# A change to a kernel

A Trainium2 kernel in raw Bass. Each change is traced through the code before it is run; then its result is given, and at the end why.

## The inputs

From the reference program:

~~~python
D_MODEL = 1024
BATCH = 1
SEQ = 256
DEPTH = 2
GRID_W = 64
CTX_LEN = 256
N_EVEN = (DEPTH + 1) // 2
N_ODD = DEPTH // 2
D_FF = 4 * D_MODEL
N_MOD = 6
EPS = 1e-6
F32 = jnp.float32
MLA_HEADS = 8
MLA_NOPE = 64
MLA_ROPE = 32
MLA_V = 64
MLA_QK = MLA_NOPE + MLA_ROPE
MLA_Q_RANK = 3 * D_MODEL // 8
MLA_KV_RANK = D_MODEL // 4
ROPE_THETA = 10000.0
Q_BLOCK = 128
GLA_HEADS = 4
GLA_DK = 64
GLA_DV = 128
GLA_GATE_RANK = 16
GLA_GATE_NORM = 16.0
GLA_CHUNK = 64
GDN_HEADS = 8
GDN_DK = 64
GDN_DV = 128
GDN_CONV = 3
GDN_CHUNK = 64
EVEN_SPLITS = (MLA_Q_RANK, MLA_KV_RANK, MLA_ROPE,
               GLA_HEADS * GLA_DK, GLA_HEADS * GLA_DK, GLA_HEADS * GLA_DV, GLA_HEADS * GLA_DV,
               2 * GLA_GATE_RANK)
EVEN_IN = 2240
MIX_WIDTH = MLA_HEADS * MLA_V + GLA_HEADS * GLA_DV
GDN_QKV = 2 * GDN_HEADS * GDN_DK + GDN_HEADS * GDN_DV
ODD_SPLITS = (GDN_QKV, GDN_HEADS * GDN_DV, 2 * GDN_HEADS, 2 * GDN_HEADS)
ODD_IN = 3104
GDN_WIDTH = GDN_HEADS * GDN_DV
ATT_HEADS = 8
def setup_inputs(seed=0):
    out = dict(first_inputs(seed))
    for name, value in second_inputs(seed + 1).items():
        if name != "x":
            out[name + "_2"] = value
    return out
def setup_inputs(seed=0):
    import zlib
    import numpy as np
    out = dict(_drawn_inputs(seed))
    spreads = {}
    factors = {'mla_q_norm': 8.0,
     'mla_kv_norm': 5.23,
     'gla_gate_bias': 3.865,
     'gla_o_norm': 3.458,
     'gdn_o_norm': 2.942,
     'conv_b_2': 25.657,
     'b_igate_2': 64.0,
     'attn_out_norm_2': 8.026,
     'mlstm_out_norm_2': 14.235}
    for name, (base, spread) in spreads.items():
        noise = np.random.default_rng([zlib.crc32(name.encode()), seed]).standard_normal(out[name].shape)
        drawn = base * np.exp(spread * noise) if base else spread * noise
        out[name] = jnp.asarray(drawn.astype(out[name].dtype))
    for name, factor in factors.items():
        out[name] = (out[name] * factor).astype(out[name].dtype)
    return out
~~~

## The kernel

This version passes the check below. Parts that the changes do not touch are left out, as marked.

~~~python
import math
from contextlib import ExitStack
import numpy as np
import concourse.bass as bass
from concourse import mybir
F32 = mybir.dt.float32
F32R = mybir.dt.float32r
I32 = mybir.dt.int32
U32 = mybir.dt.uint32
ALU = mybir.AluOpType
ACT = mybir.ActivationFunctionType
AX = mybir.AxisListType
ds = bass.ds
P = 128
D = 1024
KD = D // P
TL = 256
TC = 256
TA = TL + TC
EPS = 1e-6
PANEL = 2048
PC = PANEL // KD
# ... lines 23 to 33 left out
D_FF = 4096
# ... lines 35 to 50 left out
    early = [
        ("gla_f", P), ("gla_b", P), ("kpe_swap", P), ("chunk_start", TA),
        ("mla_q", TL), ("mla_qc", 1), ("kr_cos", TL), ("kr_sin", TL), ("gate_up", 4 * P), ("gate_bias", 4),
    ]
    late = [("rot", P), ("lev_f", LEVELS * 64), ("lev_b", LEVELS * 64), ("eye64", 64), ("causal", 2 * TL), ("invf", 1)]
    out, dram, shared = {}, 0, sum(w for _, w in common)
# ... lines 57 to 67 left out
    mlp = [PANEL] * (2 * D_FF // PC)
# ... lines 69 to 91 left out
    rot = np.zeros((P, P))
# ... lines 93 to 131 left out
        at, _, width = SMALL[name]
# ... lines 133 to 224 left out
        self.sem, self.n = sem, 0
    def then(self, eng, ins):
        self.n += 1
        ins.then_inc(self.sem, 1)
        eng.wait_ge(self.sem, self.n)
class Program:
    def __init__(self, nc, ctx, panels, rows, conditions, small, xin, pos, out):
        self.nc, self.ctx = nc, ctx
        self.suffix = ""
        self.panels, self.rows, self.conditions = panels, rows, conditions
# ... lines 235 to 241 left out
        self.xT = self.sb("x_features", [P, KD, TA])
# ... lines 243 to 248 left out
        self.dve_chain = Chain(self.sem("vector_step"))
# ... lines 250 to 255 stand in the diff
        self.split_next = {"act": 0, "dve": 0}
        self.block = None
# ... lines 258 to 260 left out
    def sb(self, name, shape, dt=F32, ctx=None):
        return (ctx or self.ctx).enter_context(self.nc.sbuf_tensor(name + self.suffix, shape, dt))
    def sem(self, name):
        return self.nc.alloc_semaphore(name=name + self.suffix)
    def c(self, name):
        _, at, width = SMALL[name]
        return self.cst[:, at:at + width]
    def take(self, count, sem, per_panel, first=0):
# ... lines 269 to 297 left out
    def split_upto(self, which, eng, m):
        while self.split_next[which] <= m:
            (self.split_act if which == "act" else self.split_dve)(eng, self.split_next[which])
            self.split_next[which] += 1
    def presplit(self, count=2):
        @self.block.scalar
        def _(act):
            self.split_upto("act", act, self.m + count - 1)
        @self.block.vector
        def _(dve):
            self.split_upto("dve", dve, self.m + count - 1)
# ... lines 309 to 321 left out
        def _(sp):
            n = self.streamed
            while n < RAW:
                sp.dma_start(self.raw[:, n, :], self.panels[n, :, :]).then_inc(self.landed[n], 16)
                n += 1
            turns = (total - n) // RAW
            with sp.Fori(0, turns) as q:
                for s in range(n, n + RAW):
                    sp.wait_ge(self.w_split, q * (2 * RAW) + 2 * (s - RAW + 1))
                    sp.dma_start(self.raw[:, s % RAW, :],
                                 self.panels[ds(q * RAW + s, 1), :, :].rearrange("a p n -> p (a n)")
                                 ).then_inc(self.landed[s % RAW], 16)
            for n in range(n + turns * RAW, total):
                sp.wait_ge(self.w_split, 2 * (n - RAW + 1))
                sp.dma_start(self.raw[:, n % RAW, :], self.panels[n, :, :]).then_inc(self.landed[n % RAW], 16)
        self.streamed = total
    def silu(self, name, source, cond, loads=True):
        landed, ready = self.sem(f"{name}_landed"), self.sem(f"{name}_ready")
# ... lines 340 to 344 left out
            def _(act):
                load(act)
# ... lines 347 to 359 left out
        silu, done, out = self.sem(f"{name}_condition_ready"), self.sem(f"{name}_products"), self.sem(f"{name}_ready")
# ... lines 361 to 367 left out
            def _(act):
                for w in ready:
                    act.wait_ge(*w)
                nc.scalar.activation(cols[:].rearrange("p v k -> p (v k)"), self.c("cond"), ACT.Silu).then_inc(silu, 1)
        def finish():
            @self.block.tensor
            def _(pe):
                pe.wait_ge(silu, 1)
                for g in range(FIRST // GROUP):
                    pe.wait_ge(landed[g], 16)
                    for k in range(KD):
                        last = nc.tensor.matmul(self.ps[:, bank, 2 * g:2 * g + 2], buf[:, 2 * g, k * P:(k + 1) * P],
                                                cols[:, 0:2, k], start=(k == 0), stop=(k == KD - 1))
                last.then_inc(done, 1)
        def row_products(dve, groups):
            for g in groups:
                if g == 0:
                    for w in rows_ready:
                        dve.wait_ge(*w)
                dve.wait_ge(landed[g], 16)
                row = buf[:, 2 * g + 1, :]
                for v in range(2):
                    if 2 * g + v:
                        dve.wait_ge(dots, 2 * g + v)
                    nc.vector.scalar_tensor_tensor(
                        row if v else self.scratch[:], row, 1.0, self.cond[v][:], ALU.mult, ALU.mult,
                        accum_out=mod[:, 2 * g + 1, v:v + 1]).then_inc(dots, 1)
# ... lines 395 to 409 left out
        done = self.sem(f"{name}_row_products")
# ... lines 411 to 413 left out
        def _(pool):
            for w in free:
                pool.wait_ge(*w)
            for i, (at, _, _, _, _) in enumerate(rows):
                if i >= nb:
                    pool.wait_ge(done, products[i - nb])
                pool.dma_start(buffers[i % nb], self.rows[at, :, :]).then_inc(landed[i % nb], 16)
# ... lines 421 to 443 left out
    def rstd(self, tmp, name, src, src_ready, groups, n, dim, matrix, bank=0, squares=None,
# ... lines 445 to 452 left out
        sq_ready, summed, root_ready, ready = (
            self.sem(f"{name}_{s}") for s in ("squares_ready", "summed", "root_ready", "rstd_ready"))
        nbanks = (g + per_bank - 1) // per_bank
        sums = self.ps[:, bank:bank + nbanks, :].rearrange("p b n -> p (b n)")[:, 0:g * n]\
            .rearrange("p (g n) -> p g n", n=n)
        @self.block.scalar
        def _(act):
            for b in range(nb):
# ... lines 461 to 466 left out
                nc.scalar.activation(squares[:, b, :], src[:, b, :], ACT.Square).then_inc(sq_ready, 1)
# ... lines 468 to 471 left out
            nc.scalar.activation(root[:], sums, first, bias=self.c("eps"), scale=1.0 / dim).then_inc(root_ready, 1)
# ... lines 473 to 476 left out
        def _(pe):
            for i, blocks in enumerate(groups):
                for b in blocks:
                    pe.wait_ge(sq_ready, b + 1)
                    last = nc.tensor.matmul(sums[:, i, :], matrix, squares[:, b, :],
                                            start=(b == blocks[0]), stop=(b == blocks[-1]))
            last.then_inc(summed, 1)
        @self.block.vector
        def _(dve):
            if meanwhile is not None:
                meanwhile(dve, sq_ready)
            if g == 1:
# ... lines 489 to 494 stand in the diff
        h_ready, ready = self.sem(f"{name}_high_ready"), self.sem(f"{name}_split_ready")
        @self.block.scalar
        def _(act):
            for k in range(nb):
                act.wait_ge(a_ready, k + 1 if counts is None else counts[k])
                nc.scalar.activation(high[:, k, :], a[:, k, :], ACT.Copy).then_inc(h_ready, 1)
        @self.block.vector
        def _(dve):
            for k in range(nb):
                dve.wait_ge(h_ready, k + 1)
                nc.vector.tensor_tensor(low[:, k, :], a[:, k, :], high[:, k, :].bitcast(F32),
                                        ALU.subtract).then_inc(ready, 1)
        return [(ready, nb)]
    def norm_modulate(self, name, weight, mod, nv, shift, scale, n, high, low, ready, bank=0, work=None,
                      scaled_x=None, split_first=2):
        nc = self.nc
        self.presplit(split_first)
        with ExitStack() as tmp:
            x = self.xT[:, :, 0:n]
            gain = self.sb(f"{name}_gain", [P, KD, nv], ctx=tmp)
            scaled, normed, high_ready, split = (self.sem(f"{name}_{s}") for s in (
# ... lines 516 to 535 left out
            def _(dve):
                for w in r_ready:
                    dve.wait_ge(*w)
                for step in range(KD + 1):
                    k = step
                    if k < KD:
                        dve.wait_ge(scaled, k + 1)
                        nc.vector.tensor_tensor(t[:, k, :], t[:, k, :], r[:, 0, :],
                                                ALU.mult).then_inc(normed, 1)
                    k = step - 1
                    if k >= 0:
# ... lines 547 to 551 left out
                        last.then_inc(split, 1)
            @self.block.scalar
            def _(act):
                for k in range(KD):
                    act.wait_ge(normed, k + 1)
                    for v in range(nv):
                        last = nc.scalar.activation(part(high, k, v), part(t, k, v), ACT.Identity,
                                                    bias=mod[:, shift + k, v:v + 1])
                    last.then_inc(high_ready, 1)
        self.presplit(2)
        return [(split, KD)]
    def modulate(self, name, weight, mod, nv, shift, scale, n, high, low, r, r_ready, t, mod_step=None, early=False,
                 meanwhile=None):
        nc, half = self.nc, n // nv
        x = self.xT[:, :, 0:n]
# ... lines 567 to 573 stand in the diff
            def _(dve):
                def gains():
                    if mod_step is not None:
                        mod_step(dve)
                    nc.vector.scalar_tensor_tensor(gain[:], mod[:, scale:scale + KD, 0:nv], 1.0,
                                                   spread(weight, 2, nv), ALU.add, ALU.mult).then_inc(gain_ready, 1)
# ... lines 580 to 586 stand in the diff
                def low_part(k):
                    dve.wait_ge(high_ready, k + 1)
                    nc.vector.tensor_tensor(low[:, k, :], t[:, k, :], high[:, k, :].bitcast(F32),
                                            ALU.subtract).then_inc(split, 1)
                if not early:
# ... lines 592 to 594 left out
                if early:
# ... lines 596 to 598 left out
                    meanwhile(dve)
                    self.split_upto("dve", dve, self.m + 1)
                    dve.wait_ge(normed, KD)
                    gains()
                lag = 1 if early else 2
                for step in range(KD + lag):
# ... lines 605 to 612 stand in the diff
            def _(act):
                if early:
                    self.split_upto("act", act, self.m + 1)
                act.wait_ge(gain_ready, 1)
                for step in range(KD + 1):
# ... lines 618 to 632 stand in the diff
               banks=(0, 1, 2, 3), after=(), beside=None, rising=False, prior=None, info=None, carry=True, first_out=None):
        nc, nb = self.nc, len(banks)
        done = self.sem(f"{name}_products")
        out = {e: self.sem(f"{name}_out_{e}") for e in sorted(set(engines))}
        ms = self.take(panels, done, per_panel)
        self.ends[ms[-1]] = (done, nblocks)
# ... lines 639 to 647 left out
        def _(pe):
            for w in x_ready if not rising else []:
                pe.wait_ge(*w)
            for q in range(nblocks):
# ... lines 652 to 662 left out
                product(q, m, self.ps[:, banks[q % nb], :]).then_inc(done, 1)
# ... lines 664 to 683 left out
        def _(act):
            take_out("act", act)
        @self.block.vector
        def _(dve):
            take_out("dve", dve)
        return [(out[e], sum(w == e for w in who)) for e in out]
    def features(self, high, low, n, nk, offset, order=None):
# ... lines 691 to 722 left out
    def feed_forward(self, name, chunks, gated, n, high, low, a_ready, y, y_free, beside=None):
# ... lines 724 to 728 left out
        sums = self.ps[:, 4:8, :].rearrange("p b (o n) -> p (b o) n", n=n) if keep else None
        up_done, down_done, r_ready, h_ready, hh_ready, hid_ready, y_ready = (
# ... lines 731 to 739 left out
        for kind, c, u in kinds:
            if kind == "up":
                m_of[kind, c, u] = self.take(1, up_done, 1, c * ups + u)[0]
# ... lines 743 to 748 stand in the diff
        hh = self.sb(f"{name}_hidden_h", [P, per, 2, n], F32R, ctx=tmp)
        hl = self.sb(f"{name}_hidden_l", [P, per, 2, n], F32R, ctx=tmp)
        ps = self.ps
        def pe_up(pe, cs, q=None):
            c = cs if q is None else q * per + cs
            for u in range(ups):
# ... lines 755 to 758 left out
                for b in range(2):
                    if cs == 0 and u == 0 and b == 0:
                        self.operand_wait = lambda k: pe.wait_ge(a_ready[0][0], k + 1)
# ... lines 762 to 767 left out
        def open_sums(pe):
            zero, any_rows = self.c("causal")[0:1, TL:TL + P], self.cst[0:1, 0:512]
            for b in (5, 6, 7, 4):
                if b == 4:
                    pe.wait_ge(a_ready[0][0], 1)
                nc.tensor.matmul(ps[:, b, :], zero, any_rows, start=True, stop=False)
        def pe_down_kept(pe, cs, q=None):
# ... lines 775 to 778 left out
            for o in range(KD):
                last = self.product3(sums[:, o, :],
                                     lambda k: self.wh[:, m % 2, k * D + o * P:k * D + (o + 1) * P],
# ... lines 782 to 787 stand in the diff
            m = m_of["down", cs, 0]
            self.wait_split(pe, m, q)
            pe.wait_ge(hid_ready, c + 1)
            for g in range(4):
                if cs > 0 or g >= 2:
                    pe.wait_ge(y_ready, c * 4 + (g - 1))
# ... lines 794 to 798 left out
                last.then_inc(down_done, 1)
        def act_up(act, cs, q=None):
# ... lines 801 to 805 left out
        def act_high(act, cs, q=None):
            c = cs if q is None else q * per + cs
            act.wait_ge(h_ready, c + 1)
            if cs >= per:
                act.wait_ge(down_done, c * signals + signals * (1 - per))
            nc.scalar.activation(hh[:, cs % per], hid[:], ACT.Copy).then_inc(hh_ready, 1)
        def dve_up(dve, cs, q=None):
# ... lines 813 to 822 left out
        def dve_low(dve, cs, q=None):
# ... lines 824 to 827 left out
        def dve_add(dve, cs, q=None, groups=range(4)):
# ... lines 829 to 849 left out
        def step(which, up, high_or_low, add, rows=lambda eng, point: None):
# ... lines 851 to 872 left out
        def _(pe):
            if keep:
                open_sums(pe)
            pe_up(pe, 0)
            def body(pe, cs, q):
                pe_up(pe, cs + 1, q)
                pe_down(pe, cs, q)
            turn(body, pe)
            pe_down(pe, chunks - 1)
        @self.block.scalar
        def _(act):
            self.split_upto("act", act, first + ups)
            act_up(act, 0)
            act_high(act, 0)
            turn(step("act", act_up, act_high, None), act)
            self.split_next["act"] = last_m + 1
        @self.block.vector
        def _(dve):
# ... lines 891 to 898 left out
            else:
                body = step("dve", dve_up, dve_low, add, beside)
                for c in range(chunks - 1):
                    body(dve, c, None)
            if not keep:
                dve_add(dve, chunks - 1)
# ... lines 905 to 919 stand in the diff
                        x, y[:, k, v * half:(v + 1) * half], mod[:, gate + k, v:v + 1], x, ALU.mult, ALU.add)
                last.then_inc(ready, 1)
        return [(ready, KD)]
# ... lines 923 to 927 left out
    high = pr.sb(f"{name}_h", [P, KD, n], F32R, ctx=scope)
    low = pr.sb(f"{name}_l", [P, KD, n], F32R, ctx=scope)
    h_ready, l_ready = pr.sem(f"{name}_high_ready"), pr.sem(f"{name}_split_ready")
    @pr.block.scalar
    def _(act):
        for k in range(KD):
            for w in ready(k) if callable(ready) else ready if k == 0 else []:
                act.wait_ge(*w)
            nc.scalar.activation(high[:, k, :], a[:, k, :], ACT.Copy).then_inc(h_ready, 1)
    @pr.block.vector
    def _(dve):
        for k in range(KD):
            dve.wait_ge(h_ready, k + 1)
            nc.vector.tensor_tensor(low[:, k, :], a[:, k, :], high[:, k, :].bitcast(F32),
                                    ALU.subtract).then_inc(l_ready, 1)
    return high, low, [(l_ready, KD)]
def spread(ap, axis, n):
    shape = list(ap.shape)
    shape.insert(axis, n)
    return ap.unsqueeze(axis).broadcast_to(shape)
def even_mixer(pr, mod, scope, norm_w, x_ready, beside, rest, first_steps, silu_c):
    nc, ps, c, ch = pr.nc, pr.ps, pr.c, pr.dve_chain
    N, H = TA, MLA_HEADS
# ... lines 951 to 965 left out
    high, low = placed("even_h", [P, KD, N], 26, F32R), placed("even_l", [P, KD, N], 34, F32R)
# ... lines 967 to 984 left out
    squares = [y[:, 0:2, :], y[:, 2:4, :]]
    rstd = [y[:, 4:6, :], y[:, 6:8, :]]
# ... lines 987 to 1099 left out
        update = lambda n: ps[:, 6 + n % 2, (n // 2) * P:(n // 2 + 1) * P]
# ... lines 1101 to 1128 left out
    def outputs_out(eng, b):
        eng.wait_ge(o_done, b + 1)
        nc.scalar.activation(gla[:, 2 * b:2 * b + 2, :], pair_banks, ACT.Copy).then_inc(o_out, 1)
        nc.scalar.activation(squares[b], pair_banks, ACT.Square).then_inc(o_squared, 1)
# ... lines 1133 to 1137 left out
            last = nc.tensor.matmul(ps[:, 6 + r, :], c("ones"), squares[b][:, r, :], start=True, stop=True)
        last.then_inc(o_summed, 1)
    def roots(eng, b):
        eng.wait_ge(o_summed, b + 1)
        nc.scalar.activation(rstd[b], pair_banks, ACT.Ln, bias=c("eps"), scale=1.0 / GLA_DV).then_inc(o_log, 1)
        eng.wait_ge(o_log, b + 1)
        nc.scalar.activation(rstd[b], rstd[b], ACT.Exp, scale=-0.5).then_inc(o_r, 1)
# ... lines 1145 to 1152 left out
    in_info, v_info, uq_info, uk_info, uv_info = ({} for _ in range(5))
    begin, finish, row_products, add_bias = first_steps
# ... lines 1155 to 1161 stand in the diff
    tmp.close()
    def log_root(eng, r, bank, dim, summed, log, ready):
# ... lines 1164 to 1188 left out
                last = nc.tensor.matmul(ps[:, 4, :], c("ones"), y[:, k, :], start=(k == 0), stop=(k == 2))
# ... lines 1190 to 1193 left out
                last = nc.tensor.matmul(ps[:, 5, :], c("ones"), y[:, 5 + k, :], start=(k == 0), stop=(k == 1))
# ... lines 1195 to 1285 left out
    def _(pool):
        pool.wait_ge(uv_info["done"], 4)
        for d in range(2):
            nc.gpsimd.memset(flat(att_gla[d]), 0.0).then_inc(zeroed[d], 1)
# ... lines 1290 to 1414 left out
    def _(dve):
# ... lines 1416 to 1419 left out
        def scale(i):
# ... lines 1421 to 1425 left out
            nc.vector.tensor_tensor(att[:, i, :].rearrange("p (h n) -> p h n", n=MV),
                                    ps[:, 4 + i // 2, :].rearrange("p (h n) -> p h n", n=MV),
                                    spread(inv[:, group], 2, MV), ALU.mult).then_inc(a_scaled, 1)
# ... lines 1429 to 1456 left out
        for n, k in enumerate((4, 5, 0, 1, 2, 3, 6, 7)):
            dve.wait_ge(y_high, n + 1)
# ... lines 1459 to 1465 stand in the diff
    y = pr.sb("odd_y", [P, H, TL], ctx=scope)
# ... lines 1467 to 1471 left out
    v_tok = pr.sb("odd_v_tok", [P, 4, 1024], ctx=inner)
    ab = pr.sb("odd_ab", [P, 4, 32], ctx=inner)
    pre_scope = ExitStack()
    pre = pr.sb("odd_conv", [P, 8, N], ctx=pre_scope)
# ... lines 1476 to 1483 stand in the diff
                        beside=lambda which, eng, p: beside(which, eng, 2))
    ab_ready = pr.linear("odd_ab_in", 1, 4, 4, pr.tokens(high, low, 4, 32, KD),
                         pr.copy_out(lambda q: ab[:, q, :]), [], prior=g_info, info=ab_info,
                         beside=lambda which, eng, p: beside(which, eng, 2))
    def conv_out(first):
        def evac(q, which, eng, bank):
            tap = lambda n: c("gdn_conv")[:, n * 16 + first + q:n * 16 + first + q + 1]
            src = bank[:, 0:N].rearrange("p (s t) -> p s t", s=2)
# ... lines 1492 to 1500 left out
    def silu_of(act, info, blocks, signal):
        for q in blocks:
            act.wait_ge(*info["taken"][q])
            nc.scalar.activation(pre[:, q, :], pre[:, q, :], ACT.Silu).then_inc(signal, 1)
# ... lines 1505 to 1528 left out
    pr.linear("odd_v", 4, 2, 8, pr.features(high, low, N, KD, tall_offset), conv_out(8),
              [], engines=("dve",), prior=ab_info, info=v_info, beside=beside_v)
    pr.linear("odd_qk", 4, 2, 8, pr.features(high, low, N, KD, tall_offset), conv_out(0),
              [], engines=("dve",), prior=v_info, info=qk_info, beside=beside_qk, carry=False)
    tmp_a.close()
# ... lines 1534 to 1539 stand in the diff
        r, _, r_ready = pr.rstd(t, "odd_k", pre[:, 4:8, :], [(qk_act, 8)], [[0], [1], [2], [3]], N, 1, c("block64"))
        @pr.block.vector
        def _(dve):
            for w in r_ready:
                dve.wait_ge(*w)
            nc.vector.tensor_tensor(kT[:], pre[:, 4:8, :], r[:], ALU.mult).then_inc(normed, 1)
    with ExitStack() as t:
        r, _, r_ready = pr.rstd(t, "odd_q", pre[:, 0:4, 0:TL], [(normed, 1)], [[0], [1], [2], [3]], TL, 1,
                                c("block64"), bank=4)
        @pr.block.vector
        def _(dve):
            for w in r_ready:
                dve.wait_ge(*w)
            nc.vector.scalar_tensor_tensor(qT[:], pre[:, 0:4, 0:TL], GDN_DK ** -0.5, r[:], ALU.mult, ALU.mult)\
                .then_inc(normed, 1)
    @pr.block.tensor
    def _(pe):
        pe.wait_ge(normed, 2)
        for b in range(4):
            for i in range(4):
                last = nc.tensor.transpose(ps[:, b, i * P:(i + 1) * P], kT[:, b, i * P:(i + 1) * P], c("ident"))
            last.then_inc(k_turned, 1)
    @pr.block.vector
    def _(dve):
        for b in range(4):
            dve.wait_ge(k_turned, b + 1)
            nc.vector.tensor_copy(k_tok[:, :, b * P:(b + 1) * P],
                                  ps[:, b, :].rearrange("p (i n) -> p i n", n=P)).then_inc(kt_ready, 1)
# ... lines 1568 to 1624 left out
    def _(pe):
        pe.wait_ge(la_ready, 1)
        for d, tri in enumerate(("tri_f", "tri_b")):
            nc.tensor.matmul(ps[:, 4, 32 * d:32 * d + 32].rearrange("p (i n) -> p i n", i=4), c(tri),
                             la[:, :, 8 * d:8 * d + 8], start=True, stop=True)
        nc.tensor.matmul(ps[:, 4, 64:128].rearrange("p (i n) -> p i n", i=4), c("ones"), la[:],
                         start=True, stop=True).then_inc(g_done, 1)
# ... lines 1632 to 1647 left out
    S = pr.sb("odd_S", [P, 2, 4, P], ctx=t)
# ... lines 1649 to 2053 left out
    pr.after_rule = (u_done, 2 * STEPS)
    t.close()
    gate_ready, done = pr.sem("odd_gate_ready"), pr.sem("odd_gated")
    with ExitStack() as t:
        @pr.block.scalar
        def _(act):
            nc.scalar.activation(gate[:], gate[:], ACT.Silu).then_inc(gate_ready, 1)
# ... lines 2061 to 2064 left out
        r, _, r_ready = pr.rstd(t, "odd_norm", y[:], [(o_out, lats)], [[h] for h in range(H)],
                                TL, GDN_DV, c("ones"), meanwhile=gated)
        @pr.block.vector
        def _(dve):
            for w in r_ready:
                dve.wait_ge(*w)
            for h in range(H):
                nc.vector.tensor_tensor(y[:, h, :], gate[:, h, :], r[:, h, :], ALU.mult).then_inc(done, 1)
# ... lines 2073 to 2078 left out
    c2 = float(np.float32(np.round((turn - c1) * 2.0 ** 20) / 2.0 ** 20))
# ... lines 2080 to 2082 left out
    angles_ready, ready = pr.sem("angles_ready"), pr.sem("rope_tables_ready")
# ... lines 2084 to 2087 left out
        def _(dve):
            dve.wait_ge(pos_in, 16)
            ch.then(dve, nc.vector.tensor_copy(k[:], pr.pos_sb[:]))
            ch.then(dve, nc.vector.tensor_scalar(ang[:], k[:], c("invf"), None, ALU.mult))
            for dst, quarter in ((sin, 0.0), (cos, 0.25)):
                ch.then(dve, nc.vector.tensor_scalar(k[:], ang[:], 1.0 / turn, quarter, ALU.mult, ALU.add))
                ch.then(dve, nc.vector.tensor_scalar(k[:], k[:], magic, None, ALU.add))
                ch.then(dve, nc.vector.tensor_scalar(k[:], k[:], magic, None, ALU.subtract))
                ch.then(dve, nc.vector.scalar_tensor_tensor(dst[:], k[:], -c1, ang[:], ALU.mult, ALU.add))
                ch.then(dve, nc.vector.scalar_tensor_tensor(dst[:], k[:], -c2, dst[:], ALU.mult, ALU.add))
                ch.then(dve, nc.vector.scalar_tensor_tensor(dst[:], k[:], -c3, dst[:], ALU.mult, ALU.add))
                ch.then(dve, nc.vector.tensor_scalar(dst[:], dst[:], quarter * turn, limit, ALU.add, ALU.min))
                last = nc.vector.tensor_scalar(dst[:], dst[:], -limit, None, ALU.max)
                last.then_inc(angles_ready, 1)
        @pr.block.scalar
        def _(act):
            act.wait_ge(angles_ready, 2)
            nc.scalar.activation(sin[:], sin[:], ACT.Sin).then_inc(ready, 1)
            nc.scalar.activation(cos[:], cos[:], ACT.Sin).then_inc(ready, 1)
    return [(ready, 2)]
def post_add(pr, name, y, y_ready, mod, gate, weight, bank, squares=None, scaled=None):
    nc, ready, normed = pr.nc, pr.sem(f"{name}_added_to_x"), pr.sem(f"{name}_normed")
    scaled = y if scaled is None else scaled
    with ExitStack() as t:
        r, _, r_ready = pr.rstd(t, name, y, y_ready, [list(range(KD))], TL, D, pr.c("ones"), bank, squares)
        gain = pr.sb(f"{name}_gain", [P, KD], ctx=t)
        @pr.block.vector
        def _(dve):
            nc.vector.tensor_tensor(gain[:], mod[:, gate:gate + KD, 0], weight, ALU.mult)
            for w in r_ready:
                dve.wait_ge(*w)
            for step in range(KD + 1):
                if step < KD:
                    nc.vector.tensor_tensor(scaled[:, step, :], y[:, step, :], r[:, 0, :],
                                            ALU.mult).then_inc(normed, 1)
                if step:
                    k, x = step - 1, pr.xT[:, step - 1, 0:TL]
                    dve.wait_ge(normed, step)
                    nc.vector.scalar_tensor_tensor(x, scaled[:, k, :], gain[:, k:k + 1], x, ALU.mult,
                                                   ALU.add).then_inc(ready, 1)
    return [(ready, KD)]
def hybrid_mixer(pr, l, mod, scope, cos, sin, pre_w, tables, qr):
    nc, ps, c, ch = pr.nc, pr.ps, pr.c, pr.dve_chain
    N, H, MH = TL, ATT_HEADS, ML_HEADS
    KI, QM, KA, OM = 2, 3, 11, 15
    high = high_y = pr.sb("mix_h", [P, KD, N], F32R, ctx=scope)
    low = low_y = pr.sb("mix_l", [P, KD, N], F32R, ctx=scope)
# ... lines 2135 to 2139 left out
    rot = pr.sb("mix_rot", [P, 8, N], ctx=inner)
# ... lines 2141 to 2145 left out
    work = pr.sb("index_work", [P, 2, N], ctx=inner)
# ... lines 2147 to 2154 left out
    S = rot[:].rearrange("p (i h) n -> p i h n", i=2)
# ... lines 2156 to 2158 left out
    (cq_squared, cq_summed, cq_rooted, cq_normed, cq_high, cq_split, gates_abs, gates_exp, gates_log, gates_ready,
     idx_rotated, idx_roped, idx_done, idx_relu, mask_ready, row_sums, ml_max, ml_total, weights_ready, em_ready,
     ka_rotated, att_roped, qk_silu, om_sigmoid, ml_products, ml_scored) = (pr.sem(f"mix_{x}") for x in (
         "cq_squared", "cq_summed", "cq_rooted", "cq_normed", "cq_high", "cq_split", "gates_abs", "gates_exp",
# ... lines 2163 to 2169 stand in the diff
        def first(q, bank):
            b = at + q - QM
# ... lines 2172 to 2174 left out
    def block_out(at):
        def evac(q, which, eng, bank):
            dst, src = pj[:, at + q, :], bank[:, 0:N]
# ... lines 2178 to 2195 left out
                last = nc.tensor.matmul(ps[:, 4, 0:N], c("ones"), cq_sq[:, k], start=(k == 0), stop=(k == 1))
# ... lines 2197 to 2242 left out
            nc.tensor.matmul(ps[:, 4, :], c("rot"), flat(qr[:, 4:6, :]), start=True, stop=True)
            nc.tensor.matmul(ps[:, 5, :], c("rot"), flat(qr[:, 6:8, :]), start=True, stop=True)
            nc.tensor.matmul(ps[:, 6, 0:N], c("rot"), pj[:, KI, :], start=True, stop=True).then_inc(idx_rotated, 1)
# ... lines 2246 to 2301 left out
            nc.tensor.matmul(at(1), wide(nlf[:, 0, h:h + 1]), c("ones"), start=False, stop=False)
# ... lines 2303 to 2305 left out
        nc.tensor.matmul(ps[:, 5, 4:8], c("ones"), lf[:, 0], start=False, stop=True).then_inc(row_sums, 1)
# ... lines 2307 to 2362 left out
                last = nc.tensor.matmul(ps[:, 4 + n, :], c("rot"), flat(src), start=True, stop=True)
# ... lines 2364 to 2537 left out
    def _(dve):
# ... lines 2539 to 2591 left out
        for i, bank in enumerate((5, 0)):
            nc.vector.tensor_tensor(att_n[:, i, :].rearrange("p (h n) -> p h n", n=64),
                                    ps[:, bank, :].rearrange("p (h n) -> p h n", n=64),
                                    spread(f_a[:, i], 2, 64), ALU.mult).then_inc(o_scaled, 1)
# ... lines 2596 to 2602 left out
def build(nc, panels, rows, conditions, small, xin, pos, out):
    with ExitStack() as ctx:
        pr = Program(nc, ctx, panels, rows, conditions, small, xin, pos, out)
        const_in, late_in, x_in = (pr.sem(f"{n}_landed") for n in ("constants", "later_constants", "x"))
# ... lines 2607 to 2609 left out
        norm = lambda name, l: pr.c(name)[:, l * KD:(l + 1) * KD]
        def mixer_out(name, y, ready, mod, nv, n, scope, mod_ready=()):
# ... lines 2612 to 2617 left out
        def mlp(l, mod, nv, n, ready, work, rows, bank=4):
            with ExitStack() as t:
                take, outs = work(t)
                beside = lambda eng, point: take(eng, rows.get(point, 0))
                y = pr.sb(f"mlp{l}_y", [P, KD, n], ctx=t)
                high = pr.sb(f"mlp{l}_a_h", [P, KD, n], F32R, ctx=t)
                low = pr.sb(f"mlp{l}_a_l", [P, KD, n], F32R, ctx=t)
# ... lines 2625 to 2639 stand in the diff
            mod = pr.mod1[0]
            load_c, silu_c, silu_ready = pr.silu("c", pr.conditions[:, 0:2, :], pr.cond, loads=False)
            cols_in, rows_in = pr.sem("condition_columns_landed"), pr.sem("last_panel_landed")
            ab = ExitStack()
            load, *first_steps, mod_ready = pr.first_modulation("mod1_0a", [(const_in, 16)], silu_ready, mod, ada_b[0], ab, 7, 16)
            @pr.block.sync
            def _(sp):
                sp.dma_start(pr.cst[:, 0:SMALL_FIRST], small[:, 0:SMALL_FIRST]).then_inc(const_in, 16)
                sp.dma_start(pr.xT[:], xin).then_inc(x_in, 16)
                load_c(sp)
                for g in range(FIRST // GROUP):
                    load(sp, g)
                    if g in (2, 4):
                        m = g // 2 - 1
                        sp.dma_start(pr.raw[:, m, :], pr.panels[m, :, :]).then_inc(pr.landed[m], 16)
                sp.dma_start(pr.raw[:, 2, :], pr.panels[2, :, :]).then_inc(pr.landed[2], 16)
# ... lines 2656 to 2659 left out
            beside = lambda eng, count: take(eng, count)
# ... lines 2661 to 2664 left out
            ready = pr.linear("even_out", 4, 2, 8, pr.features(high, low, TA, KD, tall_offset, [4, 5, 0, 1, 2, 3, 6, 7]),
                              pr.add_gated(mod, 16, 2, TA), y_split, engines=("dve",), banks=(4, 5, 6, 7),
                              after=gates_ready, rising=True,
                              beside=lambda which, eng, p: take_rest(eng, 2) if which == "dve" else None)
            ab.close()
            @pr.block.vector
            def _(dve):
                dve.wait_ge(*rest_ready[0])
# ... lines 2673 to 2678 left out
        def layer1():
            @pr.block.sync
            def _(sp):
                sp.dma_start(pr.cst[:, SMALL_SHARED:SMALL_SHARED + SMALL_W - SMALL_FIRST],
# ... lines 2683 to 2695 stand in the diff
                            (3 * N_MOD, 16, 1, pr.mod2[1], 0, b_mod[1])], slots, [pr.after_rule], []), {1: 1, 2: 1})
            done = pr.sem("final_normed")
            with ExitStack() as t:
                x = pr.xT[:, :, 0:TL]
                r, a, r_ready = pr.rstd(t, "final", x, lambda k: [(ready[0][0], k + 1)], [list(range(KD))], TL, D, pr.c("ones"))
                @pr.block.vector
# ... lines 2702 to 2709 stand in the diff
            mod = pr.mod2[l]
            take = lambda eng, count: None
# ... lines 2712 to 2718 left out
                def _(act):
                    act.dma_start(pr.pos_sb[:], pos).then_inc(pos_in, 16)
                tables = lambda: rope_tables(pr, pos_in, pr.cos, pr.sin)
            with ExitStack() as t:
# ... lines 2723 to 2725 left out
                ready = pr.linear("mix_out", 4, 2, 8,
                                  pr.features(high, low, TL, KD, tall_offset, order),
                                  pr.copy_out(lambda q: out_y[:, q, :]), y_split, rising=True,
                                  beside=lambda which, eng, p: take(eng, 1) if which == "dve" else None)
                (act_out, _), (dve_out, _) = ready
                added = post_add(pr, "mix_post", out_y[:], lambda k: [(act_out if k % 2 else dve_out, k // 2 + 1)],
                                 mod, 16, norm("mix_post", l), 4)
            with ExitStack() as t:
                y = pr.sb("ffn_y", [P, KD, TL], ctx=t)
                high = pr.sb("ffn_a_h", [P, KD, TL], F32R, ctx=t)
                low = pr.sb("ffn_a_l", [P, KD, TL], F32R, ctx=t)
                a_ready = pr.norm_modulate("ffn_pre", norm("ffn_pre", l), mod, 1, 24, 32, TL, high, low,
# ... lines 2738 to 2745 stand in the diff
        for layer in layers:
            with nc.cleanup_on_exit():
# ... lines 2748 to 2774 left out
~~~

## The check

Each version is built for the chip and then run in the instruction-level simulator with its race detector on. The run must end, and the outputs must be finite and agree with the reference within bounds. A version can fail by a data race, a semaphore race, a deadlock, NaN or inf, wrong values, a read of memory that it has not written, or a refusal by the build. The simulator fills memory that was never written with NaN and refuses most reads of bytes that still belong to an earlier tile.

## Change 1, to the kernel above

~~~diff
--- before.py
+++ after.py
@@ -250,6 +250,7 @@
         self.act_chain = Chain(self.sem("scalar_step"))
         self.pool_chain = Chain(self.sem("gpsimd_step"))
         self.slots = self.sb("mod_rows", [P, ROWS, D])
+        self.next_rstd = self.sb("next_rstd", [P, 1, TA])
         self.cond = [self.sb(f"silu_condition_{v}", [P, D]) for v in range(2)]
         self.ends = [None] * len(PLAN)
         self.m = 0
@@ -489,6 +490,11 @@
                 dve.wait_ge(root_ready, 1)
                 nc.vector.reciprocal(r[:], root[:]).then_inc(ready, 1)
         return r, squares, [(ready, 1)]
+    def next_norm(self, scope, name, n, ready, split=False):
+        return self.rstd(scope, name, self.xT[:, :, 0:n], ready, [list(range(KD))], n, D, self.c("ones"), 1,
+                         r=self.next_rstd[:, :, 0:n],
+                         between=(lambda act: self.split_upto("act", act, self.m)) if split else None,
+                         meanwhile=(lambda dve, _: self.split_upto("dve", dve, self.m)) if split else None)
     def split_blocks(self, name, a, a_ready, high, low, counts=None):
         nc = self.nc
         nb = a.shape[1]
@@ -567,7 +573,7 @@
         part = lambda buf, k, v: buf[:, k, v * half:(v + 1) * half]
         normed, gain_ready, wide, wide_late, high_ready, split = (self.sem(f"{name}_{s}") for s in (
             "normed", "gain_ready", "modulated", "modulated_late", "high_ready", "split_ready"))
-        shared = early and nv == 2
+        shared = lambda k: nv == 2 and (early or k % 2)
         with ExitStack() as tmp:
             gain = self.sb(f"{name}_gain", [P, KD, nv], ctx=tmp)
             @self.block.vector
@@ -580,7 +586,7 @@
                 def norm(k):
                     nc.vector.tensor_tensor(t[:, k, :], x[:, k, :], r, ALU.mult).then_inc(normed, 1)
                 def late_half(k):
-                    if k == 0:
+                    if k < 2:
                         dve.wait_ge(gain_ready, 1)
                     nc.vector.tensor_scalar(part(t, k, 1), part(t, k, 1), gain[:, k, 1:2],
                                             mod[:, shift + k, 1:2], ALU.mult, ALU.add).then_inc(wide_late, 1)
@@ -605,8 +611,11 @@
                     if step < KD:
                         if not early:
                             norm(step)
-                        elif shared:
+                        elif shared(step):
                             late_half(step)
+                    if not early and 0 < step <= KD and shared(step - 1):
+                        dve.wait_ge(normed, step)
+                        late_half(step - 1)
                     if step >= lag:
                         low_part(step - lag)
             @self.block.scalar
@@ -618,15 +627,15 @@
                     if step < KD:
                         k = step
                         act.wait_ge(normed, k + 1)
-                        for v in range(1 if shared else nv):
+                        for v in range(1 if shared(k) else nv):
                             last = nc.scalar.activation(part(t, k, v), part(t, k, v), ACT.Identity,
                                                         bias=mod[:, shift + k, v:v + 1], scale=gain[:, k, v:v + 1])
                         last.then_inc(wide, 1)
                     if step:
                         k = step - 1
                         act.wait_ge(wide, k + 1)
-                        if shared:
-                            act.wait_ge(wide_late, k + 1)
+                        if shared(k):
+                            act.wait_ge(wide_late, sum(map(bool, map(shared, range(k + 1)))))
                         nc.scalar.activation(high[:, k, :], t[:, k, :], ACT.Copy).then_inc(high_ready, 1)
         return [(split, KD)]
     def linear(self, name, panels, per_panel, nblocks, product, evac, x_ready, engines=("dve", "act"),
@@ -743,6 +752,7 @@
             else:
                 m_of[kind, c, u] = self.take(1, down_done, signals, signals * c)[0]
         last_m = self.m - 1
+        bank_done = self.sem(f"{name}_bank_done")
         tmp = ExitStack()
         act_buf = self.sb(f"{name}_activated", [P, 2, n], ctx=tmp)
         hid = self.sb(f"{name}_hidden", [P, 2, n], ctx=tmp)
@@ -782,6 +792,8 @@
                                      lambda k: self.wl[:, m % 2, k * D + o * P:k * D + (o + 1) * P],
                                      lambda k: hh[:, cs % per, k, :], lambda k: hl[:, cs % per, k, :], 2,
                                      opens=False, closes=(cs == chunks - 1 and o % 2 == 1))
+                if cs == chunks - 1 and o in (1, 3, 5):
+                    last.then_inc(bank_done, 1)
             last.then_inc(down_done, 1)
         def pe_down_added(pe, cs, q=None):
             c = cs if q is None else q * per + cs
@@ -905,15 +917,15 @@
             self.split_next["dve"] = last_m + 1
         tmp.close()
         if keep:
-            return sums, [(down_done, chunks)]
+            return sums, lambda k: [(bank_done, k // 2 + 1) if k < 6 else (down_done, chunks)]
         return y, [(y_ready, 4 * chunks)]
     def add_feed_forward(self, name, y, y_ready, mod, gate, nv, n):
         nc, ready, half = self.nc, self.sem(f"{name}_added_to_x"), n // nv
         @self.block.vector
         def _(dve):
-            for w in y_ready:
-                dve.wait_ge(*w)
             for k in range(KD):
+                for w in y_ready(k) if callable(y_ready) else y_ready if k == 0 else []:
+                    dve.wait_ge(*w)
                 for v in range(nv):
                     x = self.xT[:, k, v * half:(v + 1) * half]
                     last = nc.vector.scalar_tensor_tensor(
@@ -1155,7 +1167,8 @@
     tmp = ExitStack()
     begin()
     r, _, r_ready = pr.rstd(tmp, "norm1_0", pr.xT[:], x_ready, [list(range(KD))], N, D, c("ones"), 0, y,
-                           meanwhile=lambda dve, _: row_products(dve, range(2)), between=silu_c)
+                           meanwhile=lambda dve, _: row_products(dve, range(2)), between=silu_c,
+                           r=pr.next_rstd[:])
     finish()
     a_ready = pr.modulate("norm1_0", norm_w, mod, 2, 0, 8, N, high, low, r[:, 0, :], r_ready, y, mod_step=add_bias,
                           early=True, meanwhile=lambda dve: row_products(dve, range(2, FIRST // GROUP)))
@@ -1459,7 +1472,7 @@
             nc.vector.tensor_tensor(low[:, k, :], gla[:, k - 4, :] if k >= 4 else ps[:, k, :],
                                     high[:, k, :].bitcast(F32), ALU.subtract).then_inc(y_split, 1)
     return high, low, [(y_split, KD)], later
-def odd_mixer(pr, mod, scope, norm_w, ready, beside):
+def odd_mixer(pr, mod, scope, norm_w, late_ready, beside, activate):
     nc, ps, c = pr.nc, pr.ps, pr.c
     N, H = TA, GDN_HEADS
     ch = pr.dve_chain
@@ -1476,8 +1489,10 @@
     tmp_a = ExitStack()
     high = pr.sb("a1_h", [P, KD, N], F32R, ctx=tmp_a)
     low = pr.sb("a1_l", [P, KD, N], F32R, ctx=tmp_a)
-    a_ready = pr.norm_modulate("norm1_1", norm_w, mod, 2, 0, 8, N, high, low, ready, work=pre,
-                               scaled_x=v_tok.rearrange("p i (k n) -> p (i k) n", n=N), split_first=1)
+    a_ready = pr.modulate("norm1_1", norm_w, mod, 2, 0, 8, N, high, low, pr.next_rstd[:, 0, :], [],
+                          v_tok.rearrange("p i (k n) -> p (i k) n", n=N))
+    pr.presplit(2)
+    pr.block.scalar(activate)
     g_info, ab_info, v_info, qk_info = {}, {}, {}, {}
     g_ready = pr.linear("odd_g", 4, 2, 8, pr.features(high, low, TL, KD, tall_offset),
                         pr.copy_out(lambda q: gate[:, q, :]), a_ready, info=g_info, rising=True,
@@ -1534,6 +1549,11 @@
     @pr.block.scalar
     def _(act):
         silu_of(act, qk_info, (6, 7), qk_act)
+    for engine in (pr.block.scalar, pr.block.vector, pr.block.tensor, pr.block.gpsimd):
+        @engine
+        def _(eng):
+            for w in late_ready:
+                eng.wait_ge(*w)
     normed = pr.sem("odd_qk_normed")
     k_turned, kt_ready = pr.sem("odd_k_turned"), pr.sem("odd_k_tokens")
     with ExitStack() as t:
@@ -2163,7 +2183,8 @@
          "gates_log", "gates_ready", "index_rotated", "index_roped", "index_products", "index_relu", "mask_ready",
          "row_sums", "row_max", "row_total", "weights_ready", "floor_ready", "attention_rotated", "attention_roped",
          "qk_silu", "gate_sigmoid", "ml_products", "ml_scored"))
-    a_ready = pr.norm_modulate("mix_pre", pre_w, mod, 1, 0, 8, N, high, low, [], work=rot, scaled_x=qr, split_first=1)
+    a_ready = pr.modulate("mix_pre", pre_w, mod, 1, 0, 8, N, high, low, pr.next_rstd[:, 0, 0:N], [], qr)
+    pr.presplit(2)
     tables_ready = tables()
     tap = lambda b, n: c("conv_w")[:, l * 32 + n * 8 + b:l * 32 + n * 8 + b + 1]
     def conv_first(at):
@@ -2625,15 +2646,20 @@
                 a_ready = pr.norm_modulate(f"norm2_{l}", norm("norm2", l), mod, nv, 24, 32, n, high, low,
                                            lambda k: [(ready[0][0], k + 1)], bank=bank, scaled_x=y)
                 y, y_ready = pr.feed_forward(f"mlp{l}", D_FF // 256, False, n, high, low, a_ready, y, [], beside)
-                return pr.add_feed_forward(f"mlp{l}", y, y_ready + (outs[0] if l == 0 else []), mod, 40, nv, n)
+                if l == 0:
+                    added = pr.add_feed_forward("mlp0", y, y_ready + outs[0], mod, 40, nv, n)
+                    pr.next_norm(t, "norm1_1", n, lambda k: [(added[0][0], k + 1)], split=True)
+                    return added
+                pr.presplit(1)
+                return pr.add_feed_forward("mlp1", y, y_ready, mod, 40, nv, n)
         def store(ready, src):
             stored = pr.sem("out_stored")
             @pr.block.sync
             def _(sp):
-                for w in ready:
-                    sp.wait_ge(*w)
-                sp.dma_start(out, src).then_inc(stored, 16)
-                sp.wait_ge(stored, 16)
+                for k in range(0, KD, 2):
+                    sp.wait_ge(ready[0][0], k + 2)
+                    sp.dma_start(out[:, k:k + 2, :], src[:, k:k + 2, :]).then_inc(stored, 16)
+                sp.wait_ge(stored, 8 * KD)
         pair = ExitStack()
         pr.scratch = pr.sb("mod_scratch", [P, D], ctx=pair)
         def layer0():
@@ -2683,13 +2709,14 @@
                              small[:, SMALL_FIRST:]).then_inc(late_in, 16)
             pr.stream(ends[1])
             mod = pr.mod1[1]
-            _, _, silu_ready = pr.silu("c2", pr.conditions[:, 2:3, :], pr.cond[1:])
+            load, activate, silu_ready = pr.silu("c2", pr.conditions[:, 2:3, :], pr.cond[1:], loads=False)
+            pr.block.scalar(load)
             pr.cond.reverse()
             slots = [pr.slots[:, i, :] for i in range(ROWS)]
             take, _ = pr.row_work("mod2_0a", [(2 * N_MOD, 34, 1, pr.mod2[0], 0, b_mod[0])], slots, [], silu_ready)
             beside = lambda which, eng, count: take(eng, count) if which == "dve" else None
             scope = ExitStack()
-            y, ready = odd_mixer(pr, mod, scope, norm("norm1", 1), [(late_in, 16)], beside)
+            y, ready = odd_mixer(pr, mod, scope, norm("norm1", 1), [(late_in, 16)], beside, activate)
             ready = mixer_out("odd_out", y, ready, mod, 1, TL, scope)
             ready = mlp(1, mod, 1, TL, ready, lambda t: pr.row_work(
                 "mod2_0b", [(2 * N_MOD + 34, 14, 1, pr.mod2[0], 34, b_mod[0]),
@@ -2702,8 +2729,10 @@
                 def _(dve):
                     for w in r_ready:
                         dve.wait_ge(*w)
-                    pr.dve_chain.then(dve, nc.vector.tensor_tensor(x, x, r[:].broadcast_to([P, KD, TL]), ALU.mult))
-                    nc.vector.tensor_tensor(x, x, spread(norm("final", 0), 2, TL), ALU.mult).then_inc(done, 1)
+                    for k in range(KD):
+                        nc.vector.scalar_tensor_tensor(x[:, k, :], x[:, k, :], norm("final", 0)[:, k:k + 1], r[:, 0, :],
+                                                       ALU.mult, ALU.mult).then_inc(done, 1)
+                pr.next_norm(t, "mix_pre_0", TL, lambda k: [(done, k + 1)])
         def second(l):
             pr.suffix = f"_{l}"
             pr.stream(ends[2 + l])
@@ -2738,8 +2767,12 @@
                                            lambda k: [(added[0][0], k + 1)], bank=4, scaled_x=y, split_first=1)
                 sums, sums_ready = pr.feed_forward("ffn", FFN // 256, True, TL, high, low, a_ready, y, [],
                                                    (lambda eng, point: take(eng, 1)) if l == 0 else None)
+                if l == 0:
+                    pr.presplit(1)
                 ready = post_add(pr, "ffn_post", sums, sums_ready, mod, 40, norm("ffn_post", l), 0,
                                  pr.xT[:, :, TL:TA], scaled=y)
+                if l == 0:
+                    pr.next_norm(t, "mix_pre_1", TL, lambda k: [(ready[0][0], k + 1)])
             if l == 1:
                 store(ready, pr.xT[:, :, 0:TL])
         layers = [layer0, layer1, lambda: second(0), lambda: second(1)]
~~~

### Trace

1. Hunks in order.
- `next_rstd` [P,1,512] F32 is added, 2 KiB per partition.
- `next_norm` is added: `rstd` on bank 1 into `next_rstd`, with an optional split of panel `self.m`.
- `modulate`: `shared` becomes a function of k. It touches `wide`, `wide_late`, `normed` and the halves of t.
- `feed_forward`: `bank_done` is added, with increments at o = 1, 3, 5 of the last chunk. The kept return becomes a function of k.
- `add_feed_forward`: waits are taken per k.
- `norm1_0` puts r into `next_rstd`.
- `odd_mixer`: the norm becomes `modulate` with no waits, the silu moves, and the late constants are waited for after `odd_qk`.
- `hybrid_mixer`: the same change of norm.
- `mlp`: `next_norm` or `presplit(1)` at the end.
- `store`: four DMAs.
- `layer1`: silu with `loads=False`, and a fused final multiply per k with `next_norm` after it.
- `second`: `presplit(1)` and `next_norm` for l = 0.

2. `modulate`, not early, nv = 2. DVE at step 0 issues norm(0). At step 1 it issues norm(1), and shared(0) is false. At step 2 it issues norm(2), waits `normed >= 2`, then late_half(1) waits `gain_ready` because k < 2, and low_part(0) waits `high_ready >= 1`. ACT for k=1 does v=0 only and increments `wide`. At its step 2 it waits `wide >= 2` and `wide_late >= 1`. The sum over shared(0), shared(1) is 1, which matches. Does low_part(0) block what high[0] needs? High[0] needs only `wide >= 1`, since k=0 is not shared. No cycle.

3. Middle and end. At step 4 late_half(3) gives `wide_late` 2, and ACT waits 2 for k=3. At step 8 `0 < step <= KD` holds, so `normed >= 8` and late_half(7) give 4. ACT waits 4 for k=7. low_part(6) follows, and low_part(7) comes at step 9. ACT touches columns 0..255 of an odd k while DVE touches 256..511, and the Copy over both halves waits for both semaphores. For the early form shared is true for all k at nv = 2, so the count is k+1 as before. For nv = 1 it is false everywhere.

4. Who writes `next_rstd` before it is read? Layer 1 reads it with r_ready `[]`. The writer is the reciprocal in layer 0's `next_norm`. The mixers of `second(0)` and `second(1)` read what `layer1` and `second(0)` wrote, columns 0..255. Nothing inside a layer waits for these, so the order rests on `with nc.cleanup_on_exit()` around each layer. The x of the previous layer already crossed that boundary with `ready` `[]` in `mix_pre`. The body after it is left out. `norm1_0` writes all 512 columns and is consumed before `next_norm` rewrites them: the products with r precede the whole mlp through the data chain.

5. The kept sums: n=256, so o = 0,1 lie in bank 4, 2,3 in bank 5, 4,5 in bank 6, 6,7 in bank 7. `bank_done` reaches 1 after o=1, 2 after o=3, 3 after o=5. Reader k waits k//2+1: k=0 waits 1, k=5 waits 3, k=6 waits `down_done` = chunks. The Trainium skill states that matmuls complete in program order, so the last matmul of o=1 covers bank 4. A reader of bank 4 beside a PE write of bank 5 uses another bank, which that skill's PSUM page allows. Increments occur only at `cs == chunks - 1`, the same condition as `closes`.

6. Does the earlier start let something overwrite memory that PE still reads? `tmp.close()` frees hh and hl while PE may be on banks 5 to 7. In `post_add` the squares go to `xT[:, :, TL:TA]`. Root is written after `summed`, which PE issues after its down products, and gain follows the reciprocal on the DVE queue. In `final`, squares k=0 is written after the first addition. The scope then starts where mlp's scope started, and 8 KiB of squares covers y (8 KiB), if squares is placed first. y is not an operand of PE, and its ACT and DVE readers finished before `a_ready`. Root and r come after `summed`. The allocation order in `rstd` is left out, but root and r add only 2 KiB before squares in the other case. Then squares would span offsets 2 to 10 KiB, and only its block 6 or 7 could reach high at 8 KiB. Those blocks wait for `down_done` = chunks through k=6 and 7. Both placements are safe.

7. `next_norm` squares in mlp0: 16 KiB over freed hidden buffers, written after `added`, which waits `y_ready` = 4*chunks, hence after every down product. Bank 1 then has no live reader. In `layer1`, the second squares block follows `done`, after the final r. In `second(0)` it follows the additions.

8. `presplit` at layer ends asks for panel `self.m`, the first of the next layer. Which DMA lands it? `pr.stream(ends[1])` is called in layer 1, and `stream` stops at `total`. If `total` stops at layer 0's last panel, the split waits on `landed` for ever. How `ends` and `total` are formed is left out, and no printed line shows whether `total` reaches past the layer. This stays open. Splitting panel m needs panel m-2 free. In mlp1 that is the next-to-last down panel, whose products are complete without anything after the split, so that wait closes.

9. Late constants. The late DMA writes from `SMALL_SHARED`, holding rot, lev_f, lev_b, eye64, causal and invf. Before the new waits the printed uses are norm weights, `gdn_conv` and biases, none in the `late` list or the `early` list printed. `block64` and `causal` come after the waits. Four compute engines wait for 16.

10. The silu. `load` is issued on ACT, and `activate` takes act, as `silu_c` does in layer 0 through `between`. It stands after `modulate` on ACT; `modulate` does not need it, and the DVE row work that waits for it comes in `odd_g`. `pr.cond[1:]` is sliced before `reverse`, so the target tile is unchanged.

11. `store`: k = 0,2,4,6 wait 2,4,6,8. Four DMAs add 64, and `8 * KD` is 64. The final multiply: x, a [P,1] pointer scalar and r[:, 0, :] are three SBUF operands, legal for `scalar_tensor_tensor`. Each block is increment k+1 of `done`, and the `store` only follows `post_add`. y_ready for l = 0 is a list, so `y_ready + outs[0]` holds. In l = 1 the function is handled by `callable`, and `rstd` already accepts a function, as in `final`.

12. `r=` passed to `rstd`: its signature's second line is left out, as is the SBUF total for 2 KiB more. Neither can be settled here.

13. Weighing: every printed count, bank and lifetime closes. The riskiest new access is the split of the next layer's panel, resting on unseen `ends`. Next is the read of `next_rstd` with no wait, closed by the layer boundary `with nc.cleanup_on_exit()`. The forecast is a pass, with a hang at the presplit as the main alternative.

Verdict before the run: it passes the check (chance of passing: 66 in 100).

### Result

The version failed with a data race.

~~~text
RaceCondition: Single-core race (core 0)
WRITE(mix_pre_1_squares_0) without proper synchronization with prior op READ(ffn_post_rstd_0) which is DVE instruction #1652, but this WRITE is only synchronized with DVE instructions through #1649.
Prior Instruction I-15466 : DVE TensorTensor out=[dt.float32@ffn_y_0_set+768:[[2048, 128], [1, 256]]] in=[dt.float32@banks_set+2816:[[4096, 128], [1, 256]], dt.float32@ffn_post_rstd_0_set:[[256, 128], [1, 256]]] op=AluOpType.mult  update:S[ffn_post_normed_0]++1
Current Instruction I-15486 : ACT Activation wait:S[ffn_post_added_to_x_0]>=1 out=[dt.float32@mix_pre_1_squares_0_set:[[2048, 128], [1, 256]]] in=[dt.float32@x_features_set:[[4096, 128], [1, 256]], 0, 1, 0] func=ActivationFunctionType.Square  update:S[mix_pre_1_squares_ready_0]++1
~~~

## Trying a fix

ACT's first Square of `mix_pre_1` writes `mix_pre_1_squares_0` after `ffn_post_added_to_x_0` reaches 1, which covers DVE only through #1649. DVE #1652 still reads `ffn_post_rstd_0` to write `ffn_y_0` at 768, block 3. `post_add` issues multiplications 0 and 1, addition 0, multiplication 2, addition 1, multiplication 3, so reads of r and `gain` continue after the first increment. The `with ExitStack()` in `post_add` has by then released both, and the added `pr.next_norm(t, "mix_pre_1", ...)` reuses the bytes. Step 7 took the first square to follow all the additions. The repair must separate the lifetimes. Waiting for KD additions would do, but drops the per-block start, so the outer scope keeps the buffers. `final` already shares its scope, and `mlp0` adds from no such temporary.

~~~diff
--- before.py
+++ after.py
@@ -2126,8 +2126,9 @@
             nc.scalar.activation(cos[:], cos[:], ACT.Sin).then_inc(ready, 1)
     return [(ready, 2)]
-def post_add(pr, name, y, y_ready, mod, gate, weight, bank, squares=None, scaled=None):
+def post_add(pr, name, y, y_ready, mod, gate, weight, bank, squares=None, scaled=None, scope=None):
     nc, ready, normed = pr.nc, pr.sem(f"{name}_added_to_x"), pr.sem(f"{name}_normed")
     scaled = y if scaled is None else scaled
     with ExitStack() as t:
+        t = scope or t
         r, _, r_ready = pr.rstd(t, name, y, y_ready, [list(range(KD))], TL, D, pr.c("ones"), bank, squares)
         gain = pr.sb(f"{name}_gain", [P, KD], ctx=t)
@@ -2771,5 +2772,5 @@
                     pr.presplit(1)
                 ready = post_add(pr, "ffn_post", sums, sums_ready, mod, 40, norm("ffn_post", l), 0,
-                                 pr.xT[:, :, TL:TA], scaled=y)
+                                 pr.xT[:, :, TL:TA], scaled=y, scope=t)
                 if l == 0:
                     pr.next_norm(t, "mix_pre_1", TL, lambda k: [(ready[0][0], k + 1)])
~~~

With `scope=t`, `ffn_post`'s r and `gain` stay allocated until after `next_norm`, so its squares cannot cover them. The new bytes held `feed_forward` temporaries, whose readers finish before the first addition. No count changes. Space rises by about 1 to 2 KiB beside y, high, low and 8 KiB of squares, likely below the mixer's peak. `mix_post` keeps its own scope. The main risk is a later fault in `second(1)` or `store` that this race hid. Chance of passing: 87 in 100.

The patched version passed the check.

The patched version passed, which confirms that keeping `r` and `gain` through `next_norm` removes the reported race; it was not run on a chip. The patch cures the fault and keeps the per-block start. It gives up only early reuse of those bytes. The forecast's space comparison rested on left-out lines. `mix_post` still closes its own scope before the `ffn_pre` buffers are allocated, and the check accepted that place unchanged.

## Why change 1 failed

A write to bytes freed at build time must still be ordered after their last reader; the check's message states this for one pair. Before the change, no printed line allocated a buffer in the layer after `ffn_post`, so its freed bytes had no later writer there.

On a chip ACT and DVE run in parallel unless a semaphore orders them, as the Trainium skill's architecture page states. Later multiplies could therefore take squares of x for `r` (not run).

The trace in hindsight. Step 7 went wrong: "In `second(0)` it follows the additions." Block k waits only through addition k. The loop `for step in range(KD + 1):` in `post_add` leaves six multiplies by `r[:, 0, :]` still to be issued after addition 0. For `second(0)` the step never asked what the new squares could cover, as it had done for mlp0. Step 13 repeats the error with "every printed count, bank and lifetime closes".

Its reason for `layer1`, "after the final r", is also too weak. Block 0 waits for the first `done`, while seven later multiplies still read `r`. What protects that place is that `next_norm` uses the same open `t`, so `r` keeps its bytes.

The hang that step 8 left open does not occur in the simulator: the patched version keeps the `presplit(1)` calls and `ends`, and it passed. Step 12 left the space open, and the build accepted it.

To carry over. When a new buffer is allocated after a helper has closed its own scope, list the helper's freed buffers that it can overlap, and check that each write is ordered after the last reader of the bytes it covers. A wait on block 0 of a per-block semaphore does not cover an operand that every block reads.
